# A change to a kernel

A Trainium2 kernel in Tile. Each change is traced through the code before it is run; then its result is given, and at the end why.

## The inputs

From the reference program:

~~~python
D_MODEL = 1024
BATCH = 1
SEQ = 256
DEPTH = 2
N_HEADS = 16
HEAD_DIM = D_MODEL // N_HEADS
D_FF = 4 * D_MODEL
N_MIXERS = 2
N_A_LAYERS = (DEPTH + 1) // 2
N_B_LAYERS = DEPTH // 2
NUM_BUCKETS = 32
MAX_DISTANCE = 128
MOBA_BLOCK = 256
MOBA_TOPK = 3
MOBA_Q_CHUNK = 64
DSA_Q_LORA = 256
DSA_KV_LORA = 256
IDX_HEADS = 8
IDX_DIM = 64
DSA_TOPK_MAX = 256
DSA_Q_CHUNK = 128
DSA_IN_DIM = DSA_Q_LORA + DSA_KV_LORA + IDX_DIM + IDX_HEADS
EPS = 1e-6
NEG = -1e30
CHUNK = 64
Q_BLOCK = 128
NORM_EPS = 1e-6
NEG_INF = -1e30
N_EVEN = (DEPTH + 1) // 2
N_ODD = DEPTH // 2
RWKV_HEAD_DIM = 64
RWKV_WIDTH = D_MODEL // 2
RWKV_HEADS = RWKV_WIDTH // RWKV_HEAD_DIM
DECAY_LORA = 64
ICLR_LORA = 64
GATE_LORA = 160
RWKV_GN_EPS = 1e-5 * RWKV_HEAD_DIM
RWKV_SPLITS = (RWKV_WIDTH, 2 * RWKV_WIDTH, 3 * RWKV_WIDTH,
               3 * RWKV_WIDTH + DECAY_LORA, 3 * RWKV_WIDTH + DECAY_LORA + ICLR_LORA)
RWKV_COLS = 3 * RWKV_WIDTH + DECAY_LORA + ICLR_LORA + GATE_LORA
S5_GROUP = 16
def setup_inputs(seed=0):
    out = dict(first_inputs(seed))
    for name, value in second_inputs(seed + 1).items():
        if name != "x":
            out[name + "_2"] = value
    return out
def setup_inputs(seed=0):
    import zlib
    import numpy as np
    out = dict(_drawn_inputs(seed))
    spreads = {}
    factors = {'norm_xattn_2': 8.0,
     'norm_mem_2': 7.368,
     'xa_q_gain_2': 8.0,
     'xa_k_gain_2': 8.0,
     'rw_k_k_2': 2.722,
     'rw_ln_w_2': 5.502,
     'rw_ln_b_2': 3.686,
     's5_lam_re_2': 200.0,
     's5_b_glu_2': 8.0,
     'da_q_gain_2': 4.968,
     'da_k_gain_2': 5.774,
     'da_lam_q1_2': 8.0,
     'da_lam_q2_2': 2.897,
     'da_lam_k2_2': 3.914,
     'da_sub_gain_2': 3.243,
     'moe_b_router_2': 86.545}
    for name, (base, spread) in spreads.items():
        noise = np.random.default_rng([zlib.crc32(name.encode()), seed]).standard_normal(out[name].shape)
        drawn = base * np.exp(spread * noise) if base else spread * noise
        out[name] = jnp.asarray(drawn.astype(out[name].dtype))
    for name, factor in factors.items():
        out[name] = (out[name] * factor).astype(out[name].dtype)
    return out
~~~

## The kernel

This version passes the check below. Parts that the changes do not touch are left out, as marked.

~~~python
import math
from contextlib import ExitStack
import numpy as np
import concourse.bass as bass
import concourse.tile as tile
from concourse import mybir
F32 = mybir.dt.float32
F32R = mybir.dt.float32r
BF16 = mybir.dt.bfloat16
I32 = mybir.dt.int32
U8 = mybir.dt.uint8
AF = mybir.ActivationFunctionType
# ... lines 13 to 19 left out
def t_a(w, mt=2):
    k, n = w.shape
    return np.ascontiguousarray(w.reshape(k // 128, 128, n // (128 * mt), mt, 128).transpose(2, 1, 3, 0, 4)).reshape(n // (128 * mt), 128, -1)
# ... lines 23 to 31 left out
def rel_bucket(n):
    nb, md = 32, 128
# ... lines 34 to 36 left out
    large = exact + (np.log(nf / np.float32(exact)) / np.float32(math.log(md / exact)) * np.float32(nb - exact)).astype(np.int32)
    return np.where(n < exact, n, np.minimum(large, nb - 1))
def constants():
# ... lines 40 to 44 left out
    qp, kp = 128 + t[:, None], np.arange(256)[None]
    al = -slopes[None, :, None] * np.abs(qp - kp).astype(np.float32)[:, None]
    c["c_alibi"] = np.where((kp // 64 <= qp // 64)[:, None], al, np.float32(NEG)).astype(np.float32)
# ... lines 48 to 76 left out
def host(inp):
# ... lines 78 to 81 left out
    for n in ("ln_attn", "ln_mlp"):
        for i in range(2):
            cols.append((f"{n}{i}", g[n][i]))
    cols.append(("final_norm", g["final_norm"]))
    for n in ("norm_mix", "norm_xattn", "norm_mem", "norm_ffn", "xa_q_gain", "xa_k_gain"):
        for i in range(2):
            cols.append((f"{n}{i}", g[n + "_2"][i]))
    for n in ("q", "k"):
        v = g[f"da_{n}_gain_2"][0]
        cols.append((f"da_{n}_gain", np.concatenate([v, v])))
    mu = g["rw_mu_2"][0]
    cols.append(("rw_mu", np.concatenate([mu, np.zeros(96, np.float32)])))
    cols.append(("s5_b_glu", g["s5_b_glu_2"][0]))
    for n in ("w0", "a0", "k_k", "k_a", "r_k", "ln_w", "ln_b"):
        cols.append(("rw_" + n, g[f"rw_{n}_2"][0].reshape(-1)))
    cols.append(("da_sub_gain", g["da_sub_gain_2"][0]))
    cols.append(("dsa_g_q", g["dsa_g_q"][0]))
    cols.append(("dsa_g_kv", g["dsa_g_kv"][0]))
    at, parts, where = 0, [], {}
    for n, v in cols:
# ... lines 102 to 104 left out
        parts.append(p)
# ... lines 106 to 112 left out
    a["dsa_in"] = t_d(w[:, :512], 4)
# ... lines 114 to 120 left out
    a["mem"] = g["mem_2"].reshape(2, 128, 1024)
# ... lines 122 to 147 left out
    a["ff_g"], a["ff_u"] = t_a(g["ff_w_gate_2"][0]), t_a(g["ff_w_up_2"][0])
# ... lines 149 to 159 left out
class Net:
    def __init__(self, tc, a, where, es):
# ... lines 162 to 164 left out
        self.wp = p("wp", 3)
# ... lines 166 to 169 left out
        self.dr = p("dr", 1, space=DRAM)
        self.xtp = self.xt_es.enter_context(tc.tile_pool(name="xt", bufs=2))
        nc = self.nc
        self.bg, self.more, self.turn = [], None, 0
        self.queue, self.now, self.ready, self.next = [], None, [], []
# ... lines 175 to 185 left out
        self.ph = self.tc.tile_pool(name=name, bufs=2)
        return self.ph
    def w(self, src, n=2048):
        nc = self.nc
        if self.ready and self.ready[0][0] == str(src):
            return self.ready.pop(0)[1]
        self.turn = (self.turn + 1) % 6 if self.more else 0
        pool, bufs = (self.wp, 4) if not self.more or 0 < self.turn < 5 else (self.more, 2)
        raw = pool.tile([128, 2048], F32, name="raw", bufs=bufs)
        nc.sync.dma_start(raw[:, :n], src)
        his, los = [], []
        for o in range(0, n, 1024):
            c = min(1024, n - o)
            hi = self.wp.tile([128, 1024], F32R, name="hi", bufs=6)
            nc.scalar.copy(hi[:, :c], raw[:, o:o + c])
            lo = self.wp.tile([128, 1024], F32R, name="lo", bufs=6)
            nc.vector.tensor_tensor(lo[:, :c], raw[:, o:o + c], hi[:, :c].bitcast(F32), op=OP.subtract)
            his.append(hi)
            los.append(lo)
        return lambda o, c: [z[o // 1024][:, o % 1024:o % 1024 + c] for z in (his, los)]
    def acc(self):
        return self.ps.tile([128, 512], F32, name="acc")
    def pt(self):
        return self.ps.tile([128, 512], F32, name="pt")
    def mm3(self, out, l, r, first, last):
        mm = self.nc.tensor.matmul
        mm(out, l[0], r[0], start=first, stop=False)
# ... lines 213 to 221 left out
    def split(self, ps, hi, lo, scale=None):
        nc = self.nc
        if scale is None:
            nc.scalar.copy(hi, ps)
            nc.vector.tensor_tensor(lo, ps, hi.bitcast(F32), op=OP.subtract)
        else:
            nc.scalar.activation(hi, ps, AF.Copy, scale=scale)
            nc.vector.scalar_tensor_tensor(lo, ps, scale, hi.bitcast(F32), op0=OP.mult, op1=OP.subtract)
    def rms(self, xs, eps=1e-6, pool=None):
        nc = self.nc
        ss = self.sm.tile([128, 2], F32, name="ss")
        xn = [(pool or self.xtp).tile([128, 1024], F32, name=f"xn{t}", bufs=1) for t in range(2)]
        for t in range(2):
            nc.scalar.activation(xn[t], xs[t], AF.Square, accum_out=ss[:, t:t + 1])
        r = self.rstd(ss, 1024, eps)
# ... lines 237 to 245 stand in the diff
                k = 2 * k2 + j
                for t in range(2):
                    o = p[:, j * 256 + t * 128:j * 256 + t * 128 + 128]
                    if perm:
                        o = p[:, j * 256:j * 256 + 256].rearrange("p (h q c) -> p c q h", h=2, q=4)[:, 16 * t:16 * t + 16]
                    self.nc.tensor.transpose(o, xn[t][:, k * 128:(k + 1) * 128], self.ident)
            for j in range(2):
                k = 2 * k2 + j
                self.split(p[:, j * 256:j * 256 + 256], hi[:, k], lo[:, k], self.col(gname, k))
        if out is None:
            self.fill(2)
        return hi, lo
    def proj_a(self, xt, src, kt=8, mt=2):
        w = self.w(src, kt * mt * 128)
        p = self.pt()
        for m in range(mt):
# ... lines 262 to 264 left out
    def mm_b(self, p, xt, w):
        for k in range(8):
            for t in range(2):
                self.mm3(p[:, t * 256:t * 256 + 256], [q[:, k, t * 128:t * 128 + 128] for q in xt], w(k * 256, 256), k + t == 0, k == 7 and t == 1)
    def proj_b(self, xt, src):
        w = self.w(src)
        p = self.pt()
        self.mm_b(p, xt, w)
# ... lines 273 to 275 left out
    def step_d(self, acc, xt, src, kbase, first, last, kt=2, end=False, done=None):
        if end:
            self.fill(0)
        w = self.w(src)
        if end:
            self.ready = [(str(z[0]), self.w(*z)) for z in self.next[:1 if self.now else 2]]
            self.next = []
# ... lines 283 to 285 left out
        for k, t, c in order:
            l = [q[:, kbase + k, t * 128:(t + 1) * 128] for q in xt]
            self.mm3(acc[t][c], l, w(k * 1024 + c * 512, 512), first and k == 0, last and k == kt - 1)
            if done and k == kt - 1:
                done(acc, t, c)
    def proj_d(self, xt, src, order=None, end=False):
# ... lines 292 to 296 left out
    def residual(self, xs, acc, norm=True, gb=None):
        nc, sm = self.nc, self.sm
        tt, ts, stt = nc.vector.tensor_tensor, nc.vector.tensor_scalar, nc.vector.scalar_tensor_tensor
        self.fill(1)
        new = [self.xp.tile([128, 1024], F32, name="x", bufs=3) for _ in range(2)]
        xn = [self.xtp.tile([128, 1024], F32, name=f"xn{t}", bufs=1) for t in range(2)]
# ... lines 303 to 314 left out
        def scale(t):
            if gb is not None:
# ... lines 317 to 326 left out
            self.r.append(power(total(t, 0)))
# ... lines 328 to 331 left out
        for t in range(2):
            for c in range(2):
# ... lines 334 to 336 left out
                if gb is not None:
                    tt(z, z, gb[:, sl[c]], op=OP.mult)
                    nc.scalar.activation(xn[t][:, sl[c]], z, AF.Square, accum_out=ss[:, t, 1, c:c + 1])
            if t:
                rest.append(scale(0))
        rest.append(scale(1))
# ... lines 343 to 347 left out
    def t5_load(self):
# ... lines 349 to 355 left out
        self.scr = self.dr.tile([16, 128, 384], F32, name="scr")
# ... lines 357 to 376 left out
    def pair_p(self, hp, q, k, mask=None):
        nc = self.nc
        Ps = []
        for hh in range(2):
            h = 2 * hp + hh
# ... lines 382 to 385 left out
            L = self.ph.tile([128, 384], F32, name="L")
            if mask is None:
# ... lines 388 to 394 left out
            Ps.append(self.softmax(L, [(0, 128), (128, 256)])[0])
        return hp, Ps
    def pair_o(self, hp, Ps, v, ohi, olo):
        nc = self.nc
        PT = []
        for P in Ps:
            pp = self.pt()
            for j in range(3):
                nc.tensor.transpose(pp[:, j * 128:(j + 1) * 128], P[:, j * 128:(j + 1) * 128], self.ident)
            PT.append(self.ph.tile([128, 384], F32, name="PT"))
            nc.scalar.copy(PT[-1], pp[:, :384])
        po = self.pt()
        for hh, z in enumerate(PT):
            h = 2 * hp + hh
# ... lines 409 to 411 left out
        self.split(po[:, 0:256], ohi[:, hp], olo[:, hp])
    def out_steps(self, o, src, n=4, done=None):
        acc = []
        def step():
            u = step.u
            if u == 0:
                acc[:] = self.open_d()
            self.step_d(acc, o, src[u], 2 * u, u == 0, u == n - 1, end=u == n - 1, done=done if u == n - 1 else None)
# ... lines 420 to 427 stand in the diff
        m = self.sm.tile([128, 8], F32, name="mx")
        z = self.sm.tile([128, 8], F32, name="zs")
        P = self.ph.tile([128, L.shape[1]], F32, name="P", bufs=3)
        for i, (o, w) in enumerate(groups):
            nc.vector.tensor_reduce(m[:, i:i + 1], L[:, o:o + w], axis=AX.X, op=OP.max, negate=True)
        for i, (o, w) in enumerate(groups):
            nc.scalar.activation(P[:, o:o + w], L[:, o:o + w], AF.Exp, bias=m[:, i:i + 1], accum_out=z[:, i:i + 1])
        r = self.sm.tile([128, 8], F32, name="rz")
        nc.vector.reciprocal(r[:, :n], z[:, :n])
        if scaled:
            for i, (o, w) in enumerate(groups):
                if w > 128:
                    nc.scalar.mul(P[:, o:o + w], P[:, o:o + w], r[:, i:i + 1])
                else:
                    nc.vector.tensor_scalar(P[:, o:o + w], P[:, o:o + w], r[:, i:i + 1], None, op0=OP.mult)
        return P, r
    def moba(self, xs):
# ... lines 445 to 454 stand in the diff
            if done:
                self.pair_o(*done.pop(0), v, *o)
            if todo:
                done.append(self.pair_p(*todo.pop(0)))
        for u in range(4):
            q = self.ph.tile([128, 2, 256], F32, name="q", bufs=3)
            k = self.ph.tile([128, 2, 256], F32, name="k", bufs=3)
            p = self.proj_a(xt, a["moba_qk"][u])
            nc.scalar.mul(q, p.rearrange("p (m t) -> p m t", m=2), 0.125)
            slot()
            p = self.proj_a(xt, a["moba_qk"][4 + u])
            nc.vector.tensor_copy(k, p.rearrange("p (m t) -> p m t", m=2))
# ... lines 467 to 472 stand in the diff
        slot()
        out()
# ... lines 475 to 481 stand in the diff
            for k in range(4):
                for t in range(2):
                    self.mm3(acc[t], [q[:, 4 * u + k, t * 128:(t + 1) * 128] for q in xt], w(k * 512, 512), u + k == 0, u * 4 + k == 7)
# ... lines 485 to 506 left out
        for j, g in enumerate(("dsa_g_q", "dsa_g_kv")):
            hi = ph.tile([128, 2, 256], F32R, name=f"chi{j}", bufs=1)
            lo = ph.tile([128, 2, 256], F32R, name=f"clo{j}", bufs=1)
# ... lines 510 to 513 left out
            for k in range(2):
                self.split(p[:, k * 256:(k + 1) * 256], hi[:, k], lo[:, k], self.col(g, k))
            ct.append((hi, lo))
# ... lines 517 to 560 left out
        self.small_a(self.w(a["dsa_uq"]), cq, 1024, lambda m, p, n: nc.scalar.mul(q[:, m:m + n], p, 0.125))
        self.small_a(self.w(a["dsa_uk"]), ckv, 1024, lambda m, p, n: nc.vector.tensor_copy(k[:, m:m + n], p))
# ... lines 563 to 582 stand in the diff
        return self.residual(xs, out.acc)
    def small_a(self, w, xt, n, put):
        for m in range(0, n // 128, 2):
# ... lines 586 to 589 left out
            put(m, p.rearrange("p (m t) -> p m t", m=2), 2)
    def token_major(self, acc, name="v"):
        v = []
        for t in range(2):
# ... lines 594 to 596 left out
            v.append(y)
        return v
    def tick(self, n=1):
        for _ in range(n):
            if self.bg:
                try:
                    next(self.bg[0])
                except StopIteration:
                    self.bg.pop(0)
    def fill(self, *parts):
        for i in parts:
            if i == 0 and not self.now and self.queue:
                self.now = self.queue.pop(0)
                self.now[0]()
            if i and self.now:
# ... lines 612 to 620 stand in the diff
        def down(u, p):
            r = self.ph.tile([128, 512], F32, name="r")
            nc.scalar.activation(r, p, AF.Relu)
            s = self.ph.tile([128, 512], F32, name="s")
            nc.vector.tensor_tensor(s, r, r, op=OP.mult)
            hi = self.ph.tile([128, 2, 256], F32R, name="hhi")
            lo = self.ph.tile([128, 2, 256], F32R, name="hlo")
            self.split(s, f(hi), f(lo))
            self.step_d(acc, (hi, lo), a[f"mlp_dn{i}"][u], 0, u == 0, u == 15, end=u == 15)
        p = self.proj_a(xt, a[f"mlp_up{i}"][0])
        for u in range(16):
# ... lines 632 to 639 stand in the diff
            p = q
        return self.residual(xs, acc, True, gb)
    def load_x(self):
        xs = []
        for t in range(2):
            y = self.xp.tile([128, 1024], F32, name="x", bufs=3)
            self.nc.sync.dma_start(y, self.a["x"][t])
            xs.append(y)
# ... lines 648 to 650 left out
        self.nc.vector.tensor_scalar(t, self.col(name, 0, n), by, None, op0=OP.mult)
        return t
    def normed(self, p, n, sq=None):
        nc = self.nc
        g = 256 // n
        ss = self.sm.tile([128, 2 * g], F32, name="hss")
        if sq is None:
            sq = self.ph.tile([128, 2, 256], F32, name="sq")
        v = p.rearrange("p (t c) -> p t c", t=2)
        if g == 1:
            for t in range(2):
                nc.scalar.activation(sq[:, t], v[:, t], AF.Square, accum_out=ss[:, t:t + 1])
        else:
            nc.scalar.activation(sq, v, AF.Square)
            nc.vector.tensor_reduce(ss, sq.rearrange("p t (g n) -> p (t g) n", n=n), axis=AX.X, op=OP.add)
        r = self.rstd(ss, n, 1e-6, 2 * g)
        for t in range(2):
            if g == 1:
                nc.vector.tensor_scalar(sq[:, t], v[:, t], r[:, t:t + 1], None, op0=OP.mult)
        if g > 1:
            nc.vector.tensor_tensor(sq.rearrange("p t (g n) -> p (t g) n", n=n), p.rearrange("p (g n) -> p g n", n=n), r.unsqueeze(2).to_broadcast([128, 2 * g, n]), op=OP.mult)
        return sq
    def turned(self, y, pool=None):
        p = (pool or self.acc)()
        for j in range(2):
# ... lines 676 to 735 stand in the diff
                    nc.tensor.transpose(pp[:, m * 256 + i * 128:m * 256 + i * 128 + 128], P[:, i * 256 + m * 128:i * 256 + m * 128 + 128], self.ident)
            PT = ph.tile([128, 512], F32, name="PT")
# ... lines 738 to 742 left out
            f = lambda z: z[:, 2 * h:2 * h + 2].rearrange("p a b -> p (a b)")
            self.split(po, f(o[0]), f(o[1]))
# ... lines 745 to 767 stand in the diff
            s = ph.tile([128, 512], F32, name="s")
            nc.scalar.activation(s, pg, AF.Silu)
            z = ph.tile([128, 512], F32, name="r")
            nc.vector.tensor_tensor(z, s, pu, op=OP.mult)
            hi = ph.tile([128, 2, 256], F32R, name="hhi")
            lo = ph.tile([128, 2, 256], F32R, name="hlo")
            self.split(z, f(hi), f(lo))
            self.step_d(acc, (hi, lo), a["ff_d"][u], 0, u == 0, u == 10, end=u == 10)
        g = self.proj_a(xt, a["ff_g"][0])
        for u in range(11):
            q = self.proj_a(xt, a["ff_u"][u])
# ... lines 779 to 786 stand in the diff
        l_init = 0.8 - 0.6 * math.exp(-0.3 * 1)
        lv = ph.tile([128, 4, 64], F32, name="lv", bufs=1)
# ... lines 789 to 795 left out
        nlam = sm.tile([128, 1], F32, name="nlam")
        nc.vector.tensor_tensor(nlam, le[:, 1:2], le[:, 0:1], op=OP.subtract)
# ... lines 798 to 809 stand in the diff
            return self.normed(self.proj_b(xt, a["da_" + n][u]), 64)
        def turn(n, u, y):
            z = ph.tile([128, 2, 256], F32, name="da" + n)
            p = self.turned(y, self.pt)
            nc.scalar.activation(z, p.rearrange("p (i t) -> p i t", i=2), AF.Copy, scale=qg if n == "q" else kg)
            qk[n, u] = z
        def probs(h):
            q, k = (qk[n, h // 2][:, h % 2] for n in "qk")
            Ps = []
            for c in range(2):
# ... lines 820 to 823 left out
                L = ph.tile([128, 384], F32, name="L")
                nc.vector.tensor_tensor(L[:, 128:384], ps[:, 128:384], al[:, h], op=OP.add)
                nc.vector.tensor_tensor(L[:, 0:128], ps[:, 0:128], al[:, h, 128:256], op=OP.add)
                Ps.append(self.softmax(L, [(0, 128), (128, 256)], c == 0))
            (P0, _), (P1, r1) = Ps
# ... lines 829 to 851 left out
        def finish(h):
# ... lines 853 to 855 left out
            self.split(p[:, 0:256], hi[:, h], lo[:, h], sg)
        for u in range(5):
# ... lines 858 to 860 left out
            elif u:
                self.fill(0, 1)
# ... lines 863 to 869 left out
            else:
                out()
                self.fill(2)
# ... lines 873 to 879 stand in the diff
                finish(a0)
                values(b0)
            self.fill(2)
# ... lines 883 to 887 left out
    def rwkv_in(self, xt, u, o, tmp):
        nc, a = self.nc, self.a
        mt, n = (2, 128) if u < 7 else (1, 32)
# ... lines 891 to 898 left out
        nc.gpsimd.memset(z[0:n, 0:mt, 0:1], 0.0)
        for m in range(mt):
            nc.scalar.copy(z[0:n, m, 1:257].rearrange("p (c q h) -> p c q h", h=2, q=4), p[0:n, m * 256:m * 256 + 256].rearrange("p (h q c) -> p c q h", h=2, q=4))
        v = z[0:n, 0:mt, 1:257]
        dz = tmp.tile([128, 2, 256], F32, name="dz")
        nc.vector.tensor_tensor(dz[0:n, 0:mt], z[0:n, 0:mt, 0:256], v, op=OP.subtract)
        for m in range(mt):
            nc.vector.scalar_tensor_tensor(o[0:n, m], dz[0:n, m], self.col("rw_mu", 2 * u + m)[0:n], v[:, m], op0=OP.mult, op1=OP.add)
    def group_scale(self, ph, x, eps, f, bs, bst, out):
        nc, sm = self.nc, self.sm
        mm = nc.tensor.matmul
        sq, src = x
        p = self.pt()
        for m in range(4):
            mm(p[0:8, 0:256], bs[:, m], sq[:, m], start=m == 0, stop=m == 3)
        n8 = ph.tile([8, 256], F32, name="n8", bufs=1)
        if f is None:
# ... lines 916 to 926 left out
    def rwkv(self, xt, put):
# ... lines 928 to 932 left out
        load = lambda pool, shape, name, src, dt=F32: self.loaded(pool, shape, name, src, dt)
        big = lambda name, pool=keep: pool.tile([128, 4, 256], F32, name=name)
        spare = lambda i: self.xtp.tile([128, 1024], F32, name=f"xn{i}", bufs=1).rearrange("p (m t) -> p m t", m=4)
        mk = load(keep, [128, 4, 128], "mk", a["c_mk"].rearrange("p (a b) -> p a b", a=4))
        blk = load(keep, [128, 128], "blk", a["c_blk"])
        bs, bst = load(keep, [128, 4, 8], "bs", a["c_bs"]), load(keep, [8, 4, 128], "bst", a["c_bst"])
# ... lines 939 to 945 left out
        with tc.tile_pool(name="rwb", bufs=1) as pb:
# ... lines 947 to 949 left out
            wa = load(pb, [128, 512], "wa", a["rw_wa"])
            g1 = load(pb, [128, 512], "g1", a["rw_g1"])
            g2 = load(pb, [32, 512], "g2", a["rw_g2"])
# ... lines 953 to 955 left out
            with tc.tile_pool(name="rwi", bufs=2) as pi:
# ... lines 957 to 966 left out
                for m in range(0, 4, 2):
                    for dst, b0, lo, rhs in ((sig, "rw_w0", 0, th), (av, "rw_a0", 64, l[64:128, 0])):
                        p = self.pt()
                        for j in range(2):
                            mm(p[:, j * 256:j * 256 + 256], wa[lo:lo + 64, (m + j) * 128:(m + j + 1) * 128], rhs, start=True, stop=True)
                            nc.scalar.activation(dst[:, m + j], p[:, j * 256:j * 256 + 256], AF.Sigmoid, bias=self.col(b0, m + j))
                w1 = spare(0)
# ... lines 974 to 984 left out
                next(scale)
                w1, w2 = spare(0), spare(1)
# ... lines 987 to 1001 left out
                next(scale, 0)
# ... lines 1003 to 1018 left out
        mark("rw_core")
        with tc.tile_pool(name="rwd", bufs=1) as ph:
# ... lines 1021 to 1028 left out
            self.rwkv_core(ph, AR, k, av, values, vt, ktt, btt, fac, mk, (bs, bst, blk), bonus, gv, put)
# ... lines 1030 to 1033 left out
    def rwkv_core(self, ph, AR, kt, be, values, vt, ktt, btt, fac, mk, cs, bonus, gv, put):
# ... lines 1035 to 1049 left out
        with tc.tile_pool(name="rwx", bufs=1) as px:
            CA = px.tile([128, 32, 32], F32, name="CA")
            nc.gpsimd.memset(CA, 0.0)
            T, Tt = ([self.wp.tile([128, 1024], F32R, name=n, bufs=6).bitcast(F32).rearrange("p (h t) -> p h t", h=8) for _ in range(2)] for n in ("hi", "lo"))
# ... lines 1054 to 1062 left out
            L = px.tile([128, 32, 32], F32, name="L")
# ... lines 1064 to 1072 left out
            with tc.tile_pool(name="rwi", bufs=1) as pi:
# ... lines 1074 to 1076 left out
            for c in range(2):
                MG = self.wp.tile([128, 2048], F32, name="raw", bufs=4).rearrange("p (h a t) -> p h a t", h=8, a=2)
# ... lines 1079 to 1100 left out
            CTt = self.xtp.tile([128, 1024], F32, name="xn1", bufs=1).rearrange("p (r c) -> p r c", c=32)
# ... lines 1102 to 1109 left out
        with tc.tile_pool(name="rwy", bufs=1) as py:
            X = {}
            four = lambda g: [(j, 4 * g + j) for j in range(4)]
            def first(i):
# ... lines 1114 to 1119 left out
            def second(i):
# ... lines 1121 to 1128 left out
                for b in (0, 64):
                    lo, hi = slice(b, b + 32), slice(b + 32, b + 64)
                    nc.vector.tensor_copy(Tt[c][lo, sl, hi], vt_[lo, :, hi])
                    nc.scalar.copy(T[c][hi, sl, lo], v[hi, :, lo])
# ... lines 1133 to 1144 left out
            first(0)
            first(1)
            second(0)
            first(2)
# ... lines 1149 to 1162 left out
        with tc.tile_pool(name="rwz", bufs=1) as self.ph:
# ... lines 1164 to 1260 left out
    def s5_pre(self, p, pq):
        nc, a, tc = self.nc, self.a, self.tc
        tt, ts, stt = nc.vector.tensor_tensor, nc.vector.tensor_scalar, nc.vector.scalar_tensor_tensor
        self.dE = self.dr.tile([4, 128, 8, 128], F32, name="dE")
        self.dF = self.dr.tile([4, 128, 8, 128], F32, name="dF")
        self.dT = self.dr.tile([4, 128, 8, 256], F32, name="dT")
        self.dR = self.dr.tile([3, 128, 1024], F32, name="dR")
# ... lines 1268 to 1318 left out
        for z, y in zip(dn, w):
# ... lines 1320 to 1394 left out
    def s5(self, xt, keep, put):
# ... lines 1396 to 1398 left out
        raw = lambda: self.wp.tile([128, 2048], F32, name="raw", bufs=4)
        spare = lambda i: self.xtp.tile([128, 1024], F32, name=f"xn{i}", bufs=1)
# ... lines 1401 to 1445 left out
        Z, t = spare(0), spare(1)
# ... lines 1447 to 1460 left out
        y = spare(0)
# ... lines 1462 to 1476 left out
        ph = self.ph
# ... lines 1478 to 1480 left out
        hi, lo = (self.wp.tile([128, 1024], F32R, name=n, bufs=6).rearrange("p (m t) -> p m t", m=4) for n in ("hi", "lo"))
# ... lines 1482 to 1489 left out
        for m in range(4):
            self.split(yf[:, m], hi[:, m], lo[:, m])
# ... lines 1492 to 1494 left out
        for m in range(0, 4, 2):
            ps = self.pt()
            for j in range(2):
                for k in range(4):
                    self.mm3(ps[:, j * 256:j * 256 + 256], w(((m + j) * 4 + k) * 128, 128), [hi[:, k], lo[:, k]], k == 0, k == 3)
                nc.scalar.activation(o[:, m + j], ps[:, j * 256:j * 256 + 256], AF.Sigmoid, bias=self.col("s5_b_glu", m + j))
        tt(o, o, yf, op=OP.mult)
        put(fl(o))
# ... lines 1503 to 1511 stand in the diff
                self.split(z, f4(hi[:, o]), f4(lo[:, o]))
            return f
        with tc.tile_pool(name="rw", bufs=1) as self.ph:
# ... lines 1515 to 1520 stand in the diff
    def moe(self, xs, rt, out, es):
        nc, a, tc, ph, sm = self.nc, self.a, self.tc, self.ph, self.sm
        tt, ts, stt, mm = nc.vector.tensor_tensor, nc.vector.tensor_scalar, nc.vector.scalar_tensor_tensor, nc.tensor.matmul
        selr, posr, gater, ints = rt.selr, rt.posr, rt.gater, rt.ints
        hh = ph.tile([128, 2, 1024], F32R, name="hh")
        hl = ph.tile([128, 2, 1024], F32R, name="hl")
        hn = self.wp.tile([128, 2048], F32, name="raw", bufs=4).rearrange("p (t c) -> p t c", t=2)
        for t in range(2):
            with tc.issue_after(rt.behind):
                stt(hn[:, t], xs[t], rt.r[t], rt.gb, op0=OP.mult, op1=OP.mult)
            self.split(hn[:, t], hh[:, t], hl[:, t])
# ... lines 1532 to 1541 left out
        def gather(groups, name="xg"):
            OH = self.wp.tile([128, 1024], F32R, name="hi", bufs=6)[:, 0:512].rearrange("p (a b) -> p a b", a=2)
# ... lines 1544 to 1548 left out
            xg = [ph.tile([128, 8, 256], F32R, name=name + n, bufs=1) for n in "hl"]
            for src, dst, cp in ((hh, xg[0], nc.scalar.copy), (hl, xg[1], nc.vector.tensor_copy)):
# ... lines 1551 to 1563 left out
        def gather_slim(ranks):
            OH = self.wp.tile([128, 1024], F32R, name="hi", bufs=6).rearrange("p (t e a c) -> p t e a c", t=2, e=4, a=2)
# ... lines 1566 to 1568 left out
            xg = [ph.tile([128, 8, 2, 2, 64], F32R, name="xc" + n, bufs=1) for n in "hl"]
            for i, (src, cp) in enumerate(((hh, nc.scalar.copy), (hl, nc.vector.tensor_copy))):
# ... lines 1571 to 1579 left out
            for z in range(2):
# ... lines 1581 to 1586 left out
                OTs.append(OT)
            return xg, OTs
        def scatter(y, OT, s, r, cs=(0, 1), then=None):
            if then:
                parts = [self.wp.tile([128, 1024], F32R, name=n, bufs=6) for n in ("hi", "lo")]
# ... lines 1592 to 1594 left out
            for c in cs:
                if then:
# ... lines 1597 to 1600 left out
                for t in range(2):
# ... lines 1602 to 1607 left out
                    if then:
                        then(t, c)
        def unit(name, r, i):
            if r not in ids:
                ids[r] = nc.sync.value_load(ints[0:1, 0, r:r + 1], min_val=0, max_val=7)
            return self.w(a["moe_" + name][bass.ds(ids[r] * 14 + i, 1)].rearrange("o p c -> (o p) c"))
# ... lines 1614 to 1618 left out
        hparts = lambda: [ph.tile([128, 4, 128], F32R, name="hT" + n, bufs=2) for n in "hl"]
        f3 = lambda z: z.rearrange("p a b -> p (a b)")
        class Narrow:
            def __init__(me, r, f, xg, s, acc):
                me.r, me.f, me.xg, me.s, me.acc = r, f, xg, s, acc
            def load(me, n):
                return [unit(n, me.r, 2 * me.f + u) for u in range(2)]
# ... lines 1626 to 1646 left out
        class Slim:
            def __init__(me, r, f, xg, e, acc):
                me.r, me.f, me.xg, me.e, me.acc = r, f, xg, e, acc
            load = Narrow.load
# ... lines 1651 to 1659 left out
            def fin(me):
                me.z = [ph.tile([128, 512], F32, name="s", bufs=2) for _ in range(2)]
                for z, p in zip(me.z, me.p):
# ... lines 1663 to 1682 left out
        def wide():
            load = lambda n, f: [unit(n, 0, 2 * f + u) for u in range(2)]
# ... lines 1685 to 1691 left out
            for f in range(7):
                col(load("gate", f))
# ... lines 1694 to 1697 left out
                col(load("up", f))
                hT = []
                for u in range(2):
                    tt(z[u], z[u], wd[u], op=OP.mult)
                    hT.append([ph.tile([128, 4, 128], F32R, name="wT" + n, bufs=2) for n in "hl"])
                    self.split(z[u], f3(hT[u][0]), f3(hT[u][1]))
                yield
                ws = load("down", f)
# ... lines 1706 to 1729 left out
        def get(n):
            got[n] = fetch[n]()
        get("c")
        rt.gates(ph)
        self.more = es.enter_context(tc.tile_pool(name="moew", bufs=2))
        items, before, after = [], {}, {}
        gathers = {(4, 2): "a", (4, 3): "0", (6, 2): "b"}
        for r in (4, 1, 5, 2, 6, 3, 7):
            for f in range(7):
                if (r, f) in gathers:
                    before[len(items)] = lambda n=gathers[r, f]: get(n)
                if r < 4:
                    n, s = ("a", r - 1) if r < 3 else ("b", 0)
                    items.append(Narrow(r, f, lambda n=n: got[n][0], s, acc))
                else:
                    z, e = divmod(r - 4, 2)
                    items.append(Slim(r, f, lambda z=z: got["c"][0][z], e, acc))
            if r < 4:
                after[len(items) - 1] = lambda n=n, s=s, r=r: scatter(acc, got[n][1], s, r)
            else:
                after[len(items) - 1] = lambda z=z, e=e, r=r: scatter(acc, got["c"][1][z], e, r, (0, 1), put if r == 7 else None)
        put = lambda t, c: nc.sync.dma_start(out[t, :, c * 512:c * 512 + 512], xs[t][:, c * 512:c * 512 + 512])
        between = wide()
        turns = 0
        def turn(it):
            nonlocal turns
            if it and it.r > 3 and "0" in got:
                turns += 1
                if turns == 3:
                    turns = 0
                    next(between, None)
        for i, it in enumerate(items + [None]):
# ... lines 1762 to 1767 left out
            if it:
                p.append(it.col(it.load("gate")))
                turn(it)
                w = it.load("up")
            if last:
                last.prep()
            if it:
                p.append(it.col(w))
                turn(it)
            if last:
                last.down(last.load("down"))
# ... lines 1779 to 1784 left out
        assert next(between, None) is None
        mark("overflow")
        with tc.If(over > 0):
            for r in (1, 2, 4, 5, 6):
                n = nc.values_load(ints[0:1, 1, r:r + 1], min_val=0, max_val=256)
                with tc.If(n > CAPS[r]):
                    xg, OT = gather([(r, CAPS[r], 128), (r, CAPS[r], 128)])
                    for f in range(7):
                        it = Narrow(r, f, lambda: xg, 0, acc)
                        it.p = [it.col(it.load(v)) for v in ("gate", "up")]
                        it.fin()
                        it.prep()
                        it.down(it.load("down"))
# ... lines 1798 to 1800 left out
class Router:
    def __init__(self, net, ph):
        self.net, self.ph = net, ph
        nc, a = net.nc, net.a
        load = lambda shape, name, src: net.loaded(ph, shape, name, src)
        self.wr = load([128, 8, 8], "wr", a["moe_r"].rearrange("p (k e) -> p k e", k=8))
        self.br = load([128, 8], "br", a["moe_b"].to_broadcast([128, 8]))
        tri = load([128, 256], "tri", a["c_tri"])
        self.ltri = load([128, 8, 8], "ltri", a["c_ltri"].rearrange("p (a b) -> p a b", a=8))
        self.e8 = load([128, 8], "e8", a["c_e8"])
# ... lines 1811 to 1822 left out
    def step(self, xs):
        net, nc = self.net, self.net.nc
        sl = [slice(0, 512), slice(512, 1024)]
        def done(acc, t, c):
            i = 2 * t + c
            if i == 0:
                self.new += [net.xp.tile([128, 1024], F32, name="x", bufs=3) for _ in range(2)]
                self.gb = net.wp.tile([128, 1024], F32R, name="lo", bufs=6).bitcast(F32)
# ... lines 1831 to 1835 left out
    def turn(self, i):
# ... lines 1837 to 1846 left out
        sq = self.ph.tile([128, 512], F32, name="hsq", bufs=1)
        nc.scalar.activation(sq, z[:, c * 512:c * 512 + 512], AF.Square, accum_out=self.ss[:, t, c:c + 1])
    def product(self, i):
# ... lines 1850 to 1853 left out
        if c == 0:
            self.pl.append(net.pt())
# ... lines 1856 to 1859 left out
    def choose(self, t):
        net, nc, ph = self.net, self.net.nc, self.ph
# ... lines 1862 to 1867 left out
        self.r.append(r)
# ... lines 1869 to 1879 left out
        net, nc, ph = self.net, self.net.nc, self.ph
# ... lines 1881 to 1948 left out
def mark(name):
    if MARK:
        MARK(name)
def program(tc, a, where, out):
    with ExitStack() as es:
        n = Net(tc, a, where, es)
        pool = lambda name, bufs=2: tc.tile_pool(name=name, bufs=bufs)
# ... lines 1956 to 1980 stand in the diff
                xs = n.dsa(xs)
        with pool("mlp1") as n.ph:
            mark("mlp_1")
            with pool("s5p", 1) as sp, pool("s5q", 1) as sq:
                mark("mlp_1")
                n.bg = [n.s5_pre(sp, sq)]
                n.tick(2)
                n.next = [(a["rw_in"][6],), (a["rw_gd"], 256)]
                xs = n.mlp(xs, 1, 2)
                n.tick(1000)
# ... lines 1991 to 2014 stand in the diff
                xs = n.diff(xs)
# ... lines 2016 to 2022 stand in the diff
            with ExitStack() as es:
                n.moe(xs, rt, out, es)
# ... lines 2025 to 2036 left out
~~~

## The check

Each version is built for the chip and then run in the instruction-level simulator with its race detector on. The run must end, and the outputs must be finite and agree with the reference within bounds. A version can fail by a data race, a semaphore race, a deadlock, NaN or inf, wrong values, a read of memory that it has not written, or a refusal by the build. The simulator fills memory that was never written with NaN and refuses most reads of bytes that still belong to an earlier tile. Tile gives a tile its slot at its first write; tiles of one tag take their slots in the order in which the code first writes them, while other ready work may be reordered; a deadlock over slots is found when the kernel is built.

## Change 1, to the kernel above

~~~diff
--- before.py
+++ after.py
@@ -237,9 +237,9 @@
         for t in range(2):
             nc.vector.tensor_scalar(xn[t], xs[t], r[:, t:t + 1], None, op0=OP.mult)
         return xn
-    def norm_t(self, xs, gname, perm=False, out=None, first=False):
+    def norm_t(self, xs, gname, i, perm=False, out=None, first=False):
         xn = self.rms(xs) if first else self.xn
-        hi, lo = out or self.o_parts()
+        hi, lo = out or self.o_parts(i)
         for k2 in range(4):
             p = self.pt()
             for j in range(2):
@@ -420,8 +420,8 @@
             step.u += 1
         step.u, step.acc = 0, acc
         return step
-    def o_parts(self):
-        return [self.xtp.tile([128, 8, 256], F32R, name=n) for n in ("xhi", "xlo")]
+    def o_parts(self, i):
+        return [self.xtp.tile([128, 8, 256], F32R, name=f"x{n}{i}", bufs=1) for n in "hl"]
     def softmax(self, L, groups, scaled=True):
         nc = self.nc
         n = len(groups)
@@ -445,10 +445,10 @@
         nc, a = self.nc, self.a
         self.bg = [self.t5_bias(self.ph)]
         self.tick(5)
-        xt = self.norm_t(xs, "ln_attn0", first=True)
+        xt = self.norm_t(xs, "ln_attn0", 0, first=True)
         acc = self.proj_d(xt, a["moba_v"])
         v = self.token_major(acc)
-        o = self.o_parts()
+        o = self.o_parts(1)
         out = self.out_steps(o, a["moba_o"])
         todo, done = [], []
         def slot():
@@ -467,6 +467,10 @@
             self.tick(4)
             slot()
             todo += [(2 * u + j, q[:, j], k[:, j]) for j in range(2)]
+            if u == 2:
+                self.mem_parts(0)
+                for t, d in zip(self.mt, self.md):
+                    nc.gpsimd.dma_start(d, t)
         for _ in range(3):
             slot()
             out()
@@ -475,7 +479,7 @@
         return self.residual(xs, out.acc)
     def dsa(self, xs):
         nc, a, ph = self.nc, self.a, self.ph
-        xt = self.norm_t(xs, "ln_attn1")
+        xt = self.norm_t(xs, "ln_attn1", 0)
         acc = [self.acc() for _ in range(2)]
         for u in range(2):
             w = self.w(a["dsa_in"][u])
@@ -563,20 +567,16 @@
         acc = self.open_d()
         self.step_d(acc, ckv, a["dsa_uv"], 0, True, True)
         v = self.token_major(acc)
-        o = self.o_parts()
+        o = self.o_parts(1)
         out = self.out_steps(o, a["dsa_o"])
-        self.fill(0, 1, 2, 0, 1, 2)
+        self.mem_load()
         done = None
         for hp in range(8):
             z = self.pair_p(hp, q[:, hp], k[:, hp], mask)
-            if hp % 2 == 0:
-                self.fill(0, 1)
-            elif hp > 1:
+            if hp % 2 and hp > 1:
                 out()
             if done:
                 self.pair_o(*done, v, *o)
-            if hp % 2 == 0:
-                self.fill(2)
             done = z
         self.pair_o(*done, v, *o)
         out()
@@ -612,9 +612,9 @@
                 self.now[i]()
                 if i == 2:
                     self.now = None
-    def mlp(self, xs, i, ticks=0, then=None):
+    def mlp(self, xs, i, ticks=0):
         nc, a = self.nc, self.a
-        xt = self.norm_t(xs, f"ln_mlp{i}")
+        xt = self.norm_t(xs, f"ln_mlp{i}", i)
         acc = self.open_d()
         gb = None
         f = lambda z: z.rearrange("p a b -> p (a b)")
@@ -632,8 +632,6 @@
             q = self.proj_a(xt, a[f"mlp_up{i}"][u + 1]) if u < 15 else None
             down(u, p)
             self.tick(ticks)
-            if then and u == 5:
-                then()
             if i and u == 12:
                 gb = self.wp.tile([128, 1024], F32R, name="hi", bufs=6).bitcast(F32)
                 nc.sync.dma_start(gb, a["gfin"].to_broadcast([128, 1024]))
@@ -676,60 +674,63 @@
             for t in range(2):
                 self.nc.tensor.transpose(p[:, j * 256 + t * 128:j * 256 + t * 128 + 128], y[:, t, j * 128:j * 128 + 128], self.ident)
         return p
-    def mem_parts(self, l, mt):
+    def mem_parts(self, l):
         ms = self.wp.tile([128, 2048], F32, name="raw", bufs=4).rearrange("p (t c) -> p t c", t=2)
         self.nc.sync.dma_start(ms, self.a["mem"].rearrange("t p c -> p t c"))
-        self.norm_t([ms[:, t] for t in range(2)], f"norm_mem{l}", out=mt, first=True)
-    def kv_units(self, l, mt, get, put):
+        self.norm_t([ms[:, t] for t in range(2)], f"norm_mem{l}", 0, out=self.mt, first=True)
+    def mem_load(self):
+        self.mt = self.o_parts(0)
+        for t, d in zip(self.mt, self.md):
+            self.nc.gpsimd.dma_start(t, d)
+    def kv_units(self, l, get):
         nc, a = self.nc, self.a
         gain = self.col(f"xa_k_gain{l}", 0, 2)
-        def unit(h, n, hold):
+        v2 = lambda z: z.rearrange("p (a b) -> p a b", a=2)
+        def unit(h, n):
+            hold = []
             def weights():
-                hold["w"] = self.w(a[f"xa_{n}{l}"][h])
+                hold.append(self.w(a[f"xa_{n}{l}"][h]))
             def products():
-                hold["p"] = self.pt()
-                self.mm_b(hold["p"], mt, hold["w"])
+                hold.append(self.pt())
+                self.mm_b(hold[1], self.mt, hold[0])
             def rest():
-                p = hold["p"]
+                p = hold[1]
                 if n == "k":
-                    hold["t"] = t = get(h)
-                    sq = t[2].rearrange("p (a b) -> p a b", a=2) if t[2] is not None else None
-                    q = self.turned(self.normed(p, 256, sq), self.pt)
-                    hi, lo = (t[0][:, i].rearrange("p (a b) -> p a b", a=2) for i in range(2))
+                    t, sq, put = get(h, n)
+                    q = self.turned(self.normed(p, 256, sq and v2(sq)), self.pt)
+                    hi, lo = (v2(t[:, i]) for i in range(2))
                     for j in range(2):
                         self.split(q[:, j * 256:j * 256 + 256], hi[:, j], lo[:, j], gain[:, j:j + 1])
                 else:
-                    nc.vector.tensor_copy(hold["t"][1], p)
-                    put(h, hold["t"])
+                    t, put = get(h, n)
+                    nc.vector.tensor_copy(t, p)
+                put()
             return weights, products, rest
-        for h in range(4):
-            hold = {}
-            self.queue += [unit(h, n, hold) for n in "kv"]
+        self.queue += [unit(h, n) for h in range(4) for n in "kv"]
     def xattn(self, xs, l, kv, router=None):
         nc, a, ph = self.nc, self.a, self.ph
-        xt = self.norm_t(xs, f"norm_xattn{l}")
+        xt = self.norm_t(xs, f"norm_xattn{l}", 1)
         gain = self.scaled(f"xa_q_gain{l}", 2, 0.0625)
-        o = self.o_parts()
+        o = [ph.tile([128, 8, 256], F32R, name="o" + i, bufs=1) for i in "hl"]
         v2 = lambda z: z.rearrange("p (a b) -> p a b", a=2)
         out = self.out_steps(o, a[f"xa_o{l}"], 4, router and router.step(xs))
-        y, t, Ps = {}, {}, {}
+        y, Ps = {}, {}
         def proj(h):
             p = self.proj_b(xt, a[f"xa_q{l}"][h])
-            t[h] = kv(h)
             y[h] = self.normed(p, 256)
         def probs(h):
             p = self.turned(y[h], self.pt)
             q = [ph.tile([128, 2, 256], F32R, name="xq" + n) for n in ("hi", "lo")]
             for j in range(2):
                 self.split(p[:, j * 256:j * 256 + 256], q[0][:, j], q[1][:, j], gain[:, j:j + 1])
-            k = [v2(t[h][0][:, i]) for i in range(2)]
+            k = [v2(kv(h, "k")[:, i]) for i in range(2)]
             ps = self.pt()
             for i in range(2):
                 for j in range(2):
                     self.mm3(ps[:, i * 256:i * 256 + 256], [z[:, j, i * 128:i * 128 + 128] for z in q], [z[:, j] for z in k], j == 0, j == 1)
             Ps[h], _ = self.softmax(ps, [(0, 256), (256, 256)])
         def values(h):
-            P, v = Ps[h], v2(t[h][1])
+            P, v = Ps[h], v2(kv(h, "v"))
             pp = self.pt()
             for i in range(2):
                 for m in range(2):
@@ -745,23 +746,31 @@
         proj(0)
         proj(1)
         probs(0)
+        self.fill(0, 1)
         proj(2)
         values(0)
+        self.fill(2)
         probs(1)
+        self.fill(0, 1)
         proj(3)
         values(1)
+        self.fill(2)
         probs(2)
+        self.fill(0, 1)
         out()
         values(2)
+        self.fill(2)
         probs(3)
         out()
         values(3)
+        if not l:
+            self.next_kv()
         out()
         out()
         return router.end() if router else self.residual(xs, out.acc)
-    def swiglu(self, xs, then):
+    def swiglu(self, xs):
         nc, a, ph = self.nc, self.a, self.ph
-        xt = self.norm_t(xs, "norm_ffn0")
+        xt = self.norm_t(xs, "norm_ffn0", 1)
         acc = self.open_d()
         f = lambda z: z.rearrange("p a b -> p (a b)")
         def down(u, pg, pu):
@@ -779,8 +788,6 @@
             h = self.proj_a(xt, a["ff_g"][u + 1]) if u < 10 else None
             down(u, g, q)
             g = h
-            if u == 5:
-                then()
         return self.residual(xs, acc)
     def diff(self, xs):
         nc, a, ph, sm = self.nc, self.a, self.ph, self.sm
@@ -798,12 +805,12 @@
         nc.vector.tensor_scalar(nlam, nlam, -l_init, None, op0=OP.add)
         al = ph.tile([128, 8, 256], F32, name="al", bufs=1)
         nc.scalar.dma_start(al, a["c_alibi"])
-        xt = self.norm_t(xs, "norm_mix1")
+        xt = self.norm_t(xs, "norm_mix1", 1)
         v = self.token_major(self.proj_d(xt, a["da_v"]))
         qg, kg = self.scaled("da_q_gain", 1, 0.125), self.col("da_k_gain")
         sg = sm.tile([128, 1], F32, name="gsub")
         nc.vector.tensor_scalar(sg, self.col("da_sub_gain"), 1.0 - l_init, None, op0=OP.mult)
-        hi, lo = self.o_parts()
+        hi, lo = [ph.tile([128, 8, 256], F32R, name="o" + i, bufs=1) for i in "hl"]
         out = self.out_steps((hi, lo), a["da_o"])
         qk, Am, Y = {}, {}, {}
         def proj(n, u):
@@ -873,7 +880,8 @@
             if u:
                 values(a0)
                 probs(b0)
-            self.fill(0, 1)
+            if u:
+                self.fill(0, 1)
             if u < 4:
                 turn("k", u, yk)
             if u:
@@ -1503,9 +1511,8 @@
     def hybrid(self, xs):
         nc, tc = self.nc, self.tc
         f4 = lambda z: z.rearrange("p a b -> p (a b)")
-        xt = self.norm_t(xs, "norm_mix0", True)
-        hi = self.xtp.tile([128, 8, 256], F32R, name="xhi")
-        lo = self.xtp.tile([128, 8, 256], F32R, name="xlo")
+        xt = self.norm_t(xs, "norm_mix0", 0, True)
+        hi, lo = self.o_parts(1)
         def put(base):
             def f(z):
                 o = slice(base, base + 4)
@@ -1515,6 +1522,7 @@
             self.bg = [self.s5(xt, self.ph, put(4))]
             self.rwkv(xt, put(0))
         mark("hy_out")
+        self.mem_load()
         return self.residual(xs, self.proj_d((hi, lo), self.a["hy_o"], (2, 3, 0, 1), True))
     def router(self, ph):
         return Router(self, ph)
@@ -1956,25 +1964,32 @@
         xs = n.load_x()
         with pool("bias") as n.ph:
             n.t5_load()
-            with pool("moba") as n.ph:
-                mark("moba")
-                n.next = [(a["mlp_up0"][u],) for u in range(2)]
-                xs = n.moba(xs)
-            with pool("mlp0") as n.ph:
-                mark("mlp_0")
-                mt = n.o_parts()
-                k0 = n.dr.tile([4, 128, 2, 512], F32R, name="k0")
-                v0 = n.dr.tile([4, 128, 512], F32, name="v0")
-                def get(h):
-                    t = [n.wp.tile([128, 1024], F32R, name=z, bufs=6) for z in ("hi", "lo")]
-                    v = t[1].bitcast(F32)
-                    return t[0].rearrange("p (i c) -> p i c", i=2), v[:, 0:512], v[:, 512:1024]
-                def put(h, t):
-                    n.nc.gpsimd.dma_start(k0[h], t[0])
-                    n.nc.scalar.dma_start(v0[h], t[1])
-                n.kv_units(0, mt, get, put)
-                n.next = [(a["dsa_in"][u],) for u in range(2)]
-                xs = n.mlp(xs, 0, 0, lambda: n.mem_parts(0, mt))
+            with pool("mem", 1) as mp:
+                n.mt = [mp.tile([128, 8, 256], F32R, name="mt" + i) for i in "hl"]
+                n.md = [n.dr.tile([128, 8, 256], F32R, name="md" + i) for i in "hl"]
+                kv0, kd, vd = {}, *[n.dr.tile([2, 128, k, 512], z, name=m) for m, k, z in (("kd", 2, F32R), ("vd", 1, F32))]
+                def get0(h, m):
+                    if h < 2:
+                        hi, lo = (n.wp.tile([128, 1024], F32R, name=z, bufs=6) if m == "k" or z == "lo" else None for z in ("hi", "lo"))
+                        lo = lo.bitcast(F32)[:, 0:512]
+                        if m == "v":
+                            return lo, lambda: n.nc.scalar.dma_start(vd[h, :, 0], lo)
+                        hi = hi.rearrange("p (i c) -> p i c", i=2)
+                        return hi, lo, lambda: n.nc.gpsimd.dma_start(kd[h], hi)
+                    if m == "v":
+                        kv0[h, m] = n.ph.tile([128, 512], F32, name=f"v{h}", bufs=1)
+                        return kv0[h, m], lambda: None
+                    kv0[h, m] = n.ph.tile([128, 2, 512], F32R, name=f"k{h}", bufs=1)
+                    return kv0[h, m], None, lambda: None
+                n.kv_units(0, get0)
+                with pool("moba") as n.ph:
+                    mark("moba")
+                    n.next = [(a["mlp_up0"][u],) for u in range(2)]
+                    xs = n.moba(xs)
+                with pool("mlp0") as n.ph:
+                    mark("mlp_0")
+                    n.next = [(a["dsa_in"][u],) for u in range(2)]
+                    xs = n.mlp(xs, 0)
             with pool("dsa") as n.ph:
                 mark("dsa")
                 n.next = [(a["mlp_up1"][u],) for u in range(2)]
@@ -1991,24 +2006,30 @@
         mark("hybrid")
         n.next = [(a["xa_q0"][u],) for u in range(2)]
         xs = n.hybrid(xs)
-        with pool("xa0") as n.ph:
-            mark("xattn_0")
-            def load(h):
-                t = n.ph.tile([128, 2, 512], F32R, name=f"k{h}", bufs=1), n.ph.tile([128, 512], F32, name=f"v{h}", bufs=1)
-                n.nc.gpsimd.dma_start(t[0], k0[h])
-                n.nc.sync.dma_start(t[1], v0[h])
-                return t
-            assert not n.queue
-            n.next = [(a["ff_g"][0],), (a["ff_u"][0],)]
-            xs = n.xattn(xs, 0, load)
         with pool("kv1", 1) as kp:
-            kv1 = [(kp.tile([128, 2, 512], F32R, name=f"k{h}"), kp.tile([128, 512], F32, name=f"v{h}"), None) for h in range(4)]
-            mt = [kp.tile([128, 8, 256], F32R, name="mt" + i) for i in "hl"]
-            n.kv_units(1, mt, lambda h: kv1[h], lambda h, t: None)
+            kv1 = {}
+            for h in range(4):
+                kv1[h, "k"] = kp.tile([128, 2, 512], F32R, name=f"k{h}")
+                kv1[h, "v"] = kp.tile([128, 512], F32, name=f"v{h}")
+            def next_kv():
+                assert not n.queue and not n.now
+                n.mt = n.o_parts(0)
+                n.mem_parts(1)
+                n.kv_units(1, lambda h, m: (kv1[h, m], None, lambda: None) if m == "k" else (kv1[h, m], lambda: None))
+            n.next_kv = next_kv
+            with pool("xa0") as n.ph:
+                mark("xattn_0")
+                for h in range(2):
+                    kv0[h, "k"] = n.ph.tile([128, 2, 512], F32R, name=f"k{h}", bufs=1)
+                    n.nc.gpsimd.dma_start(kv0[h, "k"], kd[h])
+                    kv0[h, "v"] = n.ph.tile([128, 512], F32, name=f"v{h}", bufs=1)
+                    n.nc.sync.dma_start(kv0[h, "v"], vd[h, :, 0])
+                n.next = [(a["ff_g"][0],), (a["ff_u"][0],)]
+                xs = n.xattn(xs, 0, lambda h, m: kv0[h, m])
             with pool("ff") as n.ph:
                 mark("swiglu")
                 n.next = [(a["da_v"][u],) for u in range(2)]
-                xs = n.swiglu(xs, lambda: n.mem_parts(1, mt))
+                xs = n.swiglu(xs)
             with pool("diff") as n.ph:
                 mark("diff")
                 n.next = [(a["xa_q1"][u],) for u in range(2)]
@@ -2016,7 +2037,7 @@
             with pool("xa1") as n.ph:
                 mark("xattn_1")
                 rt = n.router(n.ph)
-                xs = n.xattn(xs, 1, lambda h: kv1[h], rt)
+                xs = n.xattn(xs, 1, lambda h, m: kv1[h, m], rt)
         n.xt_es.close()
         with pool("moe", 1) as n.ph:
             mark("moe_out")
~~~

### Trace

1. The hunks in diff order.
 - `norm_t` takes `i`. `o_parts(i)` uses tags `xh0/xl0` or `xh1/xl1` in `xtp`, one slot each, in place of `xhi/xlo` with two.
 - `moba`: indices 0 and 1. At `u == 2`, `mem_parts(0)` runs and two gpsimd DMAs copy `mt` to DRAM `md`.
 - `dsa`: `mem_load()` reloads `mt` into `xh0/xl0`; the fills inside the head loop are gone.
 - `mlp`: index `i`; `then` is dropped.
 - `mem_parts`, `mem_load`, `kv_units`: units read `self.mt`; `get` gives target, optional `sq` and `put`.
 - `xattn`: `o` moves to `ph`; three `fill(0, 1)`/`fill(2)` pairs are added; `next_kv()` runs for layer 0.
 - `swiglu`, `diff`: index 1; `o` of `diff` moves to `ph`; one `fill(0, 1)` becomes conditional on `u`.
 - `hybrid`: indices 0 and 1, and `mem_load()` before the output projection.
 - `program`: pool `mem`, DRAM `md`, `kd`, `vd`, function `get0`, and pool `kv1` enclosing `xa0`.

2. Are the one-slot `xh/xl` tags free when rewritten? `moba` has `xt` in 0 and `o` in 1; `mlp0` writes 0, whose readers were the moba projections. `dsa` has `xt` in 0 and `o` in 1, and `mem_load` rewrites 0 after the printed uses. `mlp1` uses 1, leaving `mt` in 0. `hybrid` writes 0 after the `mlp1` residual's products have read `mt`, then reloads it after `rwkv`. `xattn` 0 takes 1. Each new tile follows the last printed reader of the old one, and Tile orders the reuse. This closes on the printed lines.

3. Who writes `mt` and `md` before they are read? `mem_parts(0)` at `u == 2` writes `self.mt` in pool `mem`; the two `nc.gpsimd.dma_start(d, t)` write `md`. The first product reading `mt` is in the `fill(1)` of moba's `residual`, later. `dsa` and `hybrid` read `md` later still. PSUM is not touched by these DMAs.

4. Which unit runs where? The queue is k0, v0, k1, v1, k2, v2, k3, v3. `step_d` with `end` calls `fill(0)`, `residual` calls `fill(1)`, and the next `norm_t` without `out` calls `fill(2)`. So k0 spans moba to mlp0, v0 mlp0 to dsa, k1 dsa to mlp1, v1 mlp1 to hybrid, and k2 hybrid to `xattn` 0. The body of `proj_d` is left out, but `hybrid` passes it `True` for `end`. That leaves v2, k3, v3 for the three pairs in `xattn`, which agrees with `assert not n.queue and not n.now` in `next_kv`.

5. Do the targets survive to their readers? For h of 0 and 1, `get0` gives `wp` tiles that `put` sends to `kd[h]` and `vd[h, :, 0]`; `xa0` reloads both. Shapes are [128, 2, 512] and [128, 512] on each side. For h of 2 and 3, `get` is called in `rest`, where `n.ph` is already `xa0`. `values(2)` needs `v2`, written after `values(0)`; `probs(3)` needs `k3`; `values(3)` needs `v3`, written in the `fill(2)` after `values(2)`. The writers come first.

6. Which scratch does a k unit use in `xa0`? For h of 2 and 3 `get0` returns `None` as `sq`, so `normed` runs `sq = self.ph.tile([128, 2, 256], F32, name="sq")`. Pool `xa0` has two slots per tag by default. `proj(h)` does `y[h] = self.normed(p, 256)`, and `normed` returns that `sq` tile. So `y[h]` and the unit's scratch share two slots. `y[h]` lives until `probs(h)` transposes it with `self.turned(y[h], self.pt)`.

7. Slots of `sq` by hand:
 - `norm_t`'s `fill(2)`: k2 scratch, S1, slot A; read by its own transposes.
 - `proj(0)`: y0, slot B. `proj(1)`: y1, slot A after S1 is read.
 - `probs(0)` reads y0. `fill(0, 1)` takes v2, which uses no `sq`.
 - `proj(2)`: y2, slot B. `values(0)`, `fill(2)`: v2 copy.
 - `probs(1)` reads y1. `fill(0, 1)` takes k3 and issues its products.
 - `proj(3)`: y3, slot A. `values(1)`.
 - `fill(2)`: k3's `normed` needs a sixth tile, S6. Slot B holds y2, slot A holds y3.
 - `probs(2)`, the only reader of y2, comes after that in the code.

8. Can the scheduler move `probs(2)` ahead and so free slot B? Its first instructions are transposes into `p = (pool or self.acc)()` with `self.pt`, a tile of tag `pt`. The k3 unit calls `self.turned(self.normed(...), self.pt)`, also tag `pt`, and earlier in the code. Tiles of one tag are first written in code order, so `probs(2)`'s `pt` tile cannot be written before k3's. The k3 `pt` tile is first written by transposes reading S6. S6's first write needs slot B, which needs y2's transposes in `probs(2)`. Slot A is no way out: y3 is read in `probs(3)`, later again, through tag `pt` as well.

9. Does the number of `pt` slots break this? No: the link is the order of first writes, not the count. Does the unit's place matter? If a k unit stood in the first pair instead, its `fill(2)` would find y1 and y2 live ahead of `probs(1)`, the same cycle. Only the third pair would leave one slot, with y3 alone live.

10. Remaining places. `next_kv` rewrites `xh0` after the layer 0 units have used it, and the single-slot `xn` tiles have been transposed by then. `kv1` holds 24 KiB per partition across `xa0`, 8 KiB per partition less than the `mt` tiles and `kv1` together held before in that scope. `sq and v2(sq)` tests an access pattern for truth; nothing printed shows what that does, so it carries no weight.

11. Forecast: ownership of `mt`, `md` and the keys closes, but in `xattn` 0 the scratch of unit k3 waits for y2, y2's reader waits behind k3's `pt` tile, and that tile waits for the scratch. The cycle stands on every schedule and shows when the kernel is built, before any value is computed. A deadlock is expected.

Verdict before the run: it deadlocks (chance of passing: 6 in 100).

### Result

The version deadlocked.

~~~text
DeadlockException: Deadlock detected!
Tile sq_9336 (needed by I-9337, InstActivation from kernel.py::660) is waiting for a slot of tag 'sq' (without tag= or offset=, a tile's tag is its name) of pool 'xa0' (bufs=2); all of that tag's slots are held by sq_9132, sq_9311.
Tile hi_9682 (needed by I-9683, InstTensorCopy from kernel.py::200) is waiting for a slot of tag 'hi' (without tag= or offset=, a tile's tag is its name) of pool 'wp' (bufs=6); all of that tag's slots are held by hi_9391, hi_9395, hi_9638, hi_9642, hi_9672, hi_9676.
Tile raw_9971 (needed by I-9972, InstDMACopy from kernel.py::195) is waiting for a slot of tag 'raw' (without tag= or offset=, a tile's tag is its name) of pool 'wp' (bufs=4); all of that tag's slots are held by raw_9587, raw_9680, raw_9690, raw_9912.
If the tiles on a line above must be live at the same time, raise bufs= for their tag or give some of them another tag.
  line 2054, in kernel: with tile.TileContext(nc) as tc:
~~~

## Trying a fix

Steps 6 to 8 found it: sq_9336 is the scratch of unit k3, and sq_9132 and sq_9311 are y2 and y3 in the two slots of xa0. The hi and raw lines likely follow. A repair must supply scratch outside sq; the still unwritten value tile of the same head serves.

~~~diff
--- before.py
+++ after.py
@@ -1978,8 +1978,8 @@
                         return hi, lo, lambda: n.nc.gpsimd.dma_start(kd[h], hi)
                     if m == "v":
-                        kv0[h, m] = n.ph.tile([128, 512], F32, name=f"v{h}", bufs=1)
                         return kv0[h, m], lambda: None
                     kv0[h, m] = n.ph.tile([128, 2, 512], F32R, name=f"k{h}", bufs=1)
-                    return kv0[h, m], None, lambda: None
+                    kv0[h, "v"] = n.ph.tile([128, 512], F32, name=f"v{h}", bufs=1)
+                    return kv0[h, m], kv0[h, "v"][:, 0:512], lambda: None
                 n.kv_units(0, get0)
                 with pool("moba") as n.ph:
~~~

Units k2 and k3 no longer take sq, so only y0 to y3 use its two slots. The queue runs k before v for each head, so the v copy overwrites the scratch only after the transposes have read it, and Tile orders that. The tile existed already, so xa0 gains no bytes. The risk is a hidden fault: the space of xa0 beside kv1, or weight slots around next_kv. Neither total can be counted from the printed lines. Chance of passing: 77 in 100.

The patched version passed the check.

The build now ends and the check passes, which confirms that `xattn` 0 works without scratch of tag `sq` for k2 and k3. The patch cures the fault and keeps the change. The `tensor_copy` of a head's value unit now waits for the key unit's transposes. Scratch outside `sq` is not the only repair, as the text before the run has it: a third slot for that tag would also break this cycle, if its 2 KiB per partition fit; that was not tried. Layer 1 units still pass `None` and passed as printed. The patched version was not run on a chip.

## Why change 1 failed

The deciding rule is the one stated under the check: a slot is given at first write, and tiles of one tag are first written in code order. It ties the readers that could free a slot, in `probs(2)` and `probs(3)`, to `pt` tiles that come after the one that waits for the scratch.

Before the change, the layer 0 key units took their scratch from half of a `wp` tile of tag `lo`. They had also left the queue before `xattn`, as `assert not n.queue` required, so `y[h]` had tag `sq` to itself.

On a chip. The build stops while the instructions are being ordered, so no program exists and nothing reaches a chip.

The trace in hindsight. Steps 6 to 8 decided it, and they hold.

Step 10 is false in "8 KiB per partition less than the `mt` tiles and `kv1` together held before in that scope". The two `mt` tiles are 8 KiB each and the key and value tiles are 24 KiB, so the old sum was 40 KiB and the difference is 16 KiB. The old `kv1` pool also opened after `xa0` had closed. The verdict did not rest on this.

The build got as far as `xa0`, so `sq and v2(sq)` raised nothing on the earlier units, and the patched version passed with that line in place. Step 4 rested in part on the left-out body of `proj_d`; the wait in `xa0` agrees with its unit order. The message does not name the `pt` link of step 8.

To carry over. When background work is moved into a phase whose scratch comes from the current pool, count the live tiles of each shared tag at the point of insertion. Then check whether every reader that would free a slot is held, by the order of first writes in a shared tag or by its data, behind work that needs the new tile.
